# A change to a kernel

A Trainium2 kernel in raw Bass. Each change is traced through the code before it is run; then its result is given, and at the end why.

## The inputs

From the reference program:

~~~python
D_MODEL = 1024
BATCH = 1
SEQ = 256
DEPTH = 2
SSD_HEADS = 16
SSD_HEAD_DIM = 64
SSD_INNER = SSD_HEADS * SSD_HEAD_DIM
SSD_GROUPS = 2
SSD_STATE = 128
SSD_CONV = 4
SSD_CHUNK = 128
SSD_CONV_CH = SSD_INNER + 2 * SSD_GROUPS * SSD_STATE
DT_MIN = 1e-3
DT_MAX = 1e-1
SGU_WIDTH = 1024
SGU_GROUPS = 8
SGU_GROUP_DIM = SGU_WIDTH // SGU_GROUPS
SGU_CHUNK = 128
MLA_HEADS = 16
MLA_Q_RANK = 256
MLA_KV_RANK = 128
MLA_NOPE = 64
MLA_ROPE = 32
MLA_V = 64
MLA_QK = MLA_NOPE + MLA_ROPE
MLA_WIDTH = MLA_HEADS * MLA_V
ATTN_BLOCK = 128
ROPE_BASE = 10000.0
N_BRANCH = 3
IN_SSD = 2 * SSD_INNER + 2 * SSD_GROUPS * SSD_STATE + SSD_HEADS
IN_SGU = 2 * SGU_WIDTH
IN_MLA = MLA_Q_RANK + MLA_KV_RANK + MLA_ROPE
IN_GATE = N_BRANCH * D_MODEL
N_IN = IN_SSD + IN_SGU + IN_MLA + IN_GATE
FFN_DENSE = 2816
N_EXPERTS = 8
TOP_K = 2
FFN_EXPERT = 3584
N_DENSE = (DEPTH + 1) // 2
N_MOE = DEPTH // 2
EPS = 1e-6
LN_EPS = 1e-5
kernel_name = 'hybrid_ssd_sgu_mla_moe_block'
~~~

The reference program's inputs, by name, type and shape:

~~~text
x: float32 [1, 256, 1024]
mix_norm_g: float32 [2, 1024]
w_in: float32 [2, 1024, 8112]
conv_w: float32 [2, 4, 1536]
conv_b: float32 [2, 1536]
dt_bias: float32 [2, 16]
a_log: float32 [2, 16]
d_skip: float32 [2, 16]
ssd_norm_g: float32 [2, 1024]
sgu_ln_g: float32 [2, 1024]
sgu_ln_b: float32 [2, 1024]
sgu_w: float32 [2, 8, 128, 128]
sgu_b: float32 [2, 8, 128]
q_norm_g: float32 [2, 256]
w_uq: float32 [2, 256, 1536]
kv_norm_g: float32 [2, 128]
w_ukv: float32 [2, 128, 2048]
q_head_g: float32 [2, 96]
k_head_g: float32 [2, 96]
w_br_ssd: float32 [2, 1024, 1024]
w_br_sgu: float32 [2, 1024, 1024]
w_br_mla: float32 [2, 1024, 1024]
w_out: float32 [2, 1024, 1024]
ffn_norm_g: float32 [2, 1024]
ffn_w_gate: float32 [1, 1024, 2816]
ffn_w_up: float32 [1, 1024, 2816]
ffn_w_down: float32 [1, 2816, 1024]
router_w: float32 [1, 1024, 8]
moe_w_gate: float32 [1, 8, 1024, 3584]
moe_w_up: float32 [1, 8, 1024, 3584]
moe_w_down: float32 [1, 8, 3584, 1024]
~~~

## The kernel

This version passes the check below. Parts that the changes do not touch are left out, as marked.

~~~python
from contextlib import ExitStack
import concourse.bass as bass
from concourse import mybir
ALU = mybir.AluOpType
ACT = mybir.ActivationFunctionType
F32 = mybir.dt.float32
I32 = mybir.dt.int32
F32R = mybir.dt.float32r
AX = mybir.AxisListType
P = 128
NT = 2
D = 1024
KD = D // P
DEPTH = 2
HEADS = 16
HD = 64
QK = 96
NOPE = 64
HALF_ROPE = 16
CONV_CHUNKS = 12
TAPS = 4
EPS = 1e-6
LN_EPS = 1e-5
SCALE = QK ** -0.5
N = 512
SLOT = KD * N
FFN_DENSE = 2816
FFN_EXPERT = 3584
EXPERTS = 8
MAX_ITEMS = 11
ITEM_SLOTS = 16
C_Z, C_XBC, C_DT, C_U, C_V, C_LAT, C_GATE = 0, 1024, 2560, 2576, 3600, 4624, 5040
LAT = 416
LAT_DT = LAT + HEADS
ROWS = {}
_at = 0
for _name, _n in (("mix", 8), ("ffn", 8), ("conv_b", 12), ("conv_w", 48), ("ssd", 8), ("q", 2), ("kv", 1),
                  ("sgu_b", 8), ("ln_g", 8), ("ln_b", 8), ("q_head", 1), ("k_head", 1)):
    ROWS[_name] = _at
    _at += _n
N_ROWS = _at
CONST = {}
_at = 0
for _name, _n in (("ident", P), ("tri", P), ("before", P), ("slot", P), ("mask", 2 * P), ("cos", 2 * HALF_ROPE),
                  ("sin", 2 * HALF_ROPE), ("item", ITEM_SLOTS * EXPERTS), ("expert", ITEM_SLOTS * EXPERTS)):
    CONST[_name] = _at
    _at += _n
N_CONST = _at
def mixer_panels():
    out = [(f"xbc{n}", "in", C_XBC + N * n, N) for n in range(3)]
    out += [("lat", "in", C_LAT, LAT_DT)]
    out += [("u0", "in", C_U, N)]
    out += [("uq", "uq", 0, HEADS * QK), ("ukv", "ukv", 0, HEADS * 2 * HD)]
    out += [("u1", "in", C_U + N, N)]
    out += [(f"v{n}", "in", C_V + N * n, N) for n in range(2)]
    out += [(f"z{n}", "in", C_Z + N * n, N) for n in range(2)]
# ... lines 57 to 63 stand in the diff
    j = ["vec"] + [f"ht{t}{h}" for t in range(NT) for h in range(2)]
    j += [f"xbc{i}" for i in range(6)] + ["lat0", "lat1"]
    j += ["u00", "u01"]
    j += ["cs"] + [f"xt{t}{h}" for t in range(NT) for h in range(2)] + ["bt", "cb", "latT0", "latT1"]
    j += [f"q{t}{n}" for t in range(NT) for n in range(3)]
    j += [f"kv{t}{n}" for t in range(NT) for n in range(4)]
    j += ["u10", "u11"]
    j += ["st0", "st1", "yo0", "yo1"] + [f"rb0{q}" for q in range(4)]
    j += ["v00", "v01", "yd00", "yd01"] + [f"rb1{q}" for q in range(4)]
    j += ["v10", "v11", "yd10", "yd11"] + [f"z{n}{t}" for n in range(2) for t in range(NT)]
    j += ["wt0", "wt1", "lng0", "lng1", "lnb0", "lnb1"]
    j += closing("ssd")
# ... lines 76 to 82 stand in the diff
        elif i[1] == 3:
            j += [f"{i[0]}{t}" for t in range(NT)]
    j += [x for i in BOTH_GATES_FIRST[:4] for x in closing_part("mla", i)]
    j += ["mT00", "mT10"] + closing_part("mla", 4) + ["mT01", "mT11"]
    for h in range(2):
        j += [f"out{h}{t}" for t in range(NT)]
# ... lines 89 to 118 stand in the diff
    return bank
def bank_of(name):
    return BANK[name]
def closing_part(br, i):
    if i == 1:
        return [f"yT_{br}{t}{h}" for t in range(NT) for h in range(2)]
    what, n = (("gate", 0), None, ("br", 0), ("gate", 1), ("br", 1))[i]
    return [f"{what}_{br}{n}{t}" for t in range(NT)]
BOTH_GATES_FIRST = (0, 1, 3, 2, 4)
# ... lines 128 to 170 stand in the diff
MOE_RING = 7
DENSE_PANELS = [(c, min(N, FFN_DENSE - c)) for c in range(0, FFN_DENSE, N)]
MOE_PANELS = [(c, N) for c in range(0, FFN_EXPERT, N)]
LAYER_USES = len(PANELS) + 3 * len(DENSE_PANELS)
LAYER_FILLS = [len(range(s, LAYER_USES, RING)) for s in range(RING)]
assert 3 * len(MOE_PANELS) % MOE_RING == 0
ITEM_USES = 3 * len(MOE_PANELS) // MOE_RING
MIXER_HI_SLOTS = 4
MIXER_AHEAD = 3
HI_SLOTS = 6
AHEAD = 4
# ... lines 182 to 189 stand in the diff
    for job in JOBS:
        name, last = job[:-1], job[-1]
        if job.startswith("xbc"):
            n = int(last)
# ... lines 194 to 200 stand in the diff
        order += [(use_of[p], r) for p, r in now]
        before_job[job] = len(order)
    return order, before_job
MIXER_PIECES, NEEDED = piece_order()
assert len(MIXER_PIECES) == len(set(MIXER_PIECES)) == 4 * (len(PANELS) - len(WHOLE))
def pieces_used():
    used, counted = {}, 0
    for c, (use, r) in enumerate(MIXER_PIECES):
        name = PANELS[use][0]
        ends = name.startswith("xbc") and r % 2 or r == 3
        counted += not ends
        if not ends:
            used[c] = ("piece", counted)
        elif name.startswith("xbc"):
            used[c] = ("job", f"xbc{2 * int(name[3:]) + r // 2}")
        else:
            used[c] = ("job", name + "1")
    return used
USED = pieces_used()
class Split:
    def __init__(self, widths):
        n = len(widths)
        self.widths = widths
        self.order = [("gate", 0), ("up", 0)]
        for i in range(1, n):
            self.order += [("gate", i), ("up", i), ("down", i - 1)]
        self.order += [("down", n - 1)]
        self.at = {x: u for u, x in enumerate(self.order)}
        self.pieces = []
        self.first = []
        for u, (kind, i) in enumerate(self.order):
            self.first.append(len(self.pieces))
            step = D if kind == "down" else KD // 4 * widths[i]
            total = (widths[i] // P if kind == "down" else KD) * (D if kind == "down" else widths[i])
            self.pieces += [(u, o, step, o + step == total) for o in range(0, total, step)]
        self.first.append(len(self.pieces))
    def through(self, kind, i):
        return self.first[self.at[(kind, i)] + 1]
DENSE = Split([w for _, w in DENSE_PANELS])
MOE = Split([w for _, w in MOE_PANELS])
EARLY = 4
STRAIGHT = EXPERTS - 1
BLOCKS_MORE = MAX_ITEMS - EXPERTS
assert len(MOE.pieces) % HI_SLOTS == 0 and EARLY <= MOE.first[1]
SCATTER_BANKS = (6, 7, 1, 3)
MOE_SLOTS = (4, 5, 6, 2, 0, 1, 3)
SLOT_FREE_AFTER = {4: "yT_mla11", 5: "yT_mla11", 6: "br_mla11", 3: "out11"}
EACH_LAYER = {
    "squared": 2, "mean_made": 1, "rooted": 1, "normed": 2, "conv_made": 6, "silu_made": 6, "dt_neg": 1, "dt_log": 1,
    "a_exp": 1, "adt_made": 1, "tail_made": 1, "cs_exp": 2, "xs_made": 2, "xd_made": 1, "decay_made": 8, "mt_made": 8,
    "y_made": 4, "ysq_made": 4, "ymean_made": 1, "yroot_made": 1, "y_normed": 2, "y_scale_made": 1, "latsq_made": 2,
    "latmean_made": 1, "latroot_made": 1, "lat_normed": 2, "kv_copied": 8, "gated": 12, "hsq_made": 4, "hmean_made": 1,
    "hroot_made": 1, "hnorm_made": 3, "max_made": 12, "prob_made": 12, "o_made": 12, "var_made": 1, "vroot_made": 1,
    "v_normed": 2, "fsquared": 2, "fmean_made": 1, "frooted": 1, "frs_made": 1, "h_hi_made": 4, "h_lo_made": 4,
    "yT_hi_made": 16, "yT_lo_made": 4, "dt_exp": 1,
    "mixer_hi_made": len(MIXER_PIECES), "mixer_lo_made": len(MIXER_PIECES),
    "mixer_piece_used": sum(what == "piece" for what, _ in USED.values())}
# ... lines 258 to 273 left out
def hybrid_trunk(nc, A, out):
    with ExitStack() as ctx:
# ... lines 276 to 295 left out
        ps = ctx.enter_context(nc.psum_tensor("ps", [P, 8, N], F32))
# ... lines 297 to 337 left out
        gate, at = piece(at, NT, N)
# ... lines 339 to 353 left out
        items, at = piece(at, 8, ITEM_SLOTS * EXPERTS)
# ... lines 355 to 379 left out
        def by(ap, **kw):
            (n1, s1), = [(a, b) for a, b in kw.items()]
# ... lines 382 to 416 left out
        before = cst("before", P)
# ... lines 418 to 423 left out
        def spread(ap, n):
# ... lines 425 to 434 left out
        vec_in = sem("vec_in")
        vec_used = sem("vec_used")
        x_made = sem("x_made")
# ... lines 438 to 444 left out
        def local(name):
            s = sem(name)
            numbers.append(s.num)
            return s
        bank_full = local("bank_full")
# ... lines 450 to 453 left out
        S = {name: local(name) for name in (
            "squared", "mean_made", "rooted", "normed", "conv_made", "silu_made", "dt_neg", "dt_log", "a_exp",
            "adt_made", "tail_made", "cs_exp", "xs_made", "xd_made", "decay_made", "mt_made", "y_made", "ysq_made",
            "ymean_made", "yroot_made", "y_normed", "y_scale_made",
            "latsq_made", "latmean_made", "latroot_made", "lat_normed",
            "kv_copied", "gated", "hsq_made", "hmean_made", "hroot_made", "hnorm_made", "max_made",
# ... lines 460 to 474 left out
        def job_done(eng, name):
            L = layer[id(eng)]
            eng.wait_ge(bank_full, L * len(JOBS) + JOB[name] + 1)
        def keep_ahead(eng, name):
            if id(eng) in splitters and JOB[name] >= JOB["xbc0"]:
                splitters[id(eng)](NEEDED[name] + (MIXER_AHEAD if NEEDED[name] != NEEDED["q00"] or JOB[name] > JOB["q00"]
# ... lines 481 to 506 left out
        def given(eng, name):
            keep_ahead(eng, name)
            b = bank_of(name)
            L = layer[id(eng)]
            eng.wait_ge(bank_free[b], L * bank_uses[b] + BANK_USE[name] + 1)
# ... lines 512 to 539 left out
        def halves(name):
            return sorted(((t, hh) for t in range(NT) for hh in range(2)), key=lambda x: JOB[f"{name}{x[0]}{x[1]}"])
        def begin(eng, turn):
            eng.wait_ge(go, turn)
# ... lines 544 to 546 left out
        W = {"in": rows(A["w_in"]), "uq": rows(A["w_uq"]), "ukv": rows(A["w_ukv"]), "ssd": rows(A["w_br_ssd"]),
             "sgu": rows(A["w_br_sgu"]), "mla": rows(A["w_br_mla"]), "out": rows(A["w_out"])}
# ... lines 549 to 558 left out
        def _(sp):
# ... lines 560 to 562 left out
            for L in range(DEPTH):
                one = slice(L, L + 1)
                def panel(use):
# ... lines 566 to 589 left out
                for use in range(RING):
                    panel(use)
# ... lines 592 to 598 left out
                for use in range(RING, len(PANELS)):
                    panel(use)
# ... lines 601 to 613 left out
            moe_w = {kind: A[f"moe_w_{kind}"][0].rearrange("e (k p) n -> e p k n", p=P) for kind in ("gate", "up", "down")}
# ... lines 615 to 625 left out
            for e in range(EXPERTS):
                for u in range(len(MOE.order)):
                    s, n = moe_slot(u), u // MOE_RING
                    if e == 0 and n == 0 and s in SLOT_FREE_AFTER:
                        sp.wait_ge(bank_full, (DEPTH - 1) * len(JOBS) + JOB[SLOT_FREE_AFTER[s]] + 1)
# ... lines 631 to 668 left out
        def _(pe):
            turn = [0]
            unreleased = []
            claimed = []
            def bank(name):
                n, b = BANK_USE[name], bank_of(name)
                claimed.append(name)
# ... lines 676 to 681 left out
            def done(ins):
                claimed.remove(JOBS[turn[0]])
                turn[0] += 1
# ... lines 685 to 690 left out
            def turn_over(name, parts):
                b = bank(name)
# ... lines 693 to 703 left out
            def ffn(split, tiles, slot_of, lhs, acc, before, before_turn=None, before_down=None, past=0, in_first=None):
# ... lines 705 to 713 left out
                for c, (u, at_, n, ends) in enumerate(split.pieces):
# ... lines 715 to 723 left out
                    for t in range(tiles):
# ... lines 725 to 733 left out
                        else:
                            b = ps[:, (0 if kind == "gate" else 2) + t, 0:width]
# ... lines 736 to 747 left out
                    if ends:
                        unreleased.append((s, S["panel_done"], before["panel_done"] + panels_past + u + 1))
# ... lines 750 to 760 left out
            for L in range(DEPTH):
                layer[id(pe)] = L
                turn[0] = 0
                use = [0]
                def panel(name):
# ... lines 766 to 769 left out
                    if name in WHOLE:
# ... lines 771 to 778 left out
                def project(name, lhs, upto=4, between=None):
                    s, _, width = panel(name)
                    banks = [bank(f"{name}{t}") for t in range(NT)]
                    def quarters(first, end):
                        for r in range(first, end):
# ... lines 784 to 800 left out
                        if end == 4:
                            unreleased.append((s, bank_full, L * len(JOBS) + JOB[f"{name}1"] + 1))
                    quarters(0, upto)
                    return quarters
                def close_part(br, i, y, ready, between=None):
                    if i == 1:
                        for t in range(NT):
                            ready(t)
                            for hh in range(2):
                                turn_over(f"yT_{br}{t}{hh}",
                                          [y[:, t, c * P:(c + 1) * P] for c in range(4 * hh, 4 * hh + 4)])
                        return
                    what, n = (("gate", 0), None, ("br", 0), ("gate", 1), ("br", 1))[i]
                    if i == 2 and br == "ssd":
                        passed(pe, "yT_lo_made", 4)
                    elif i == 2:
                        for t in range(NT):
                            for hh in range(2):
                                given(pe, f"yT_{br}{t}{hh}")
                    project(f"{what}_{br}{n}", hsplit if what == "gate" else ssplit if br == "ssd" else ysplit,
# ... lines 821 to 829 left out
                done(pe.transpose(bank("vec")[:, 0:P], vec[:, :], ident))
# ... lines 831 to 839 left out
                for n in range(3):
                    s, _, _ = panel(f"xbc{n}")
                    for i in range(2):
                        b = bank(f"xbc{2 * n + i}")
# ... lines 844 to 854 left out
                    unreleased.append((s, bank_full, L * len(JOBS) + turn[0]))
# ... lines 856 to 859 left out
                b = bank("cs")
# ... lines 861 to 871 left out
                b = bank("cb")
# ... lines 873 to 881 left out
                s, w, _ = panel("uq")
                for t in range(NT):
                    given(pe, f"latT{t}")
                    for n in range(3):
                        b = bank(f"q{t}{n}")
# ... lines 887 to 891 left out
                unreleased.append((s, bank_full, L * len(JOBS) + turn[0]))
                s, w, _ = panel("ukv")
                for t in range(NT):
                    for n in range(4):
                        b = bank(f"kv{t}{n}")
# ... lines 897 to 899 left out
                unreleased.append((s, bank_full, L * len(JOBS) + turn[0]))
# ... lines 901 to 903 left out
                for g in range(2):
                    done(pe.matmul(bank(f"st{g}")[:], b_tok[:, g, :], xd[:, g * N:(g + 1) * N], start=True, stop=True))
                for g in range(2):
                    given(pe, f"st{g}")
                    done(pe.matmul(bank(f"yo{g}")[:], xc[:, 10 + g, P:2 * P], prev[:, g, :], start=True, stop=True))
                for c in range(NT):
                    for qd in range(4):
                        b = bank(f"rb{c}{qd}")
                        for i in range(4):
                            hh = 4 * qd + i
                            last = pe.matmul(b[:, i * P:(i + 1) * P], adt[:, c, hh:hh + 1].to_broadcast([P, P]), tri,
                                             start=True, stop=True)
                        done(last)
                    project(f"v{c}", hsplit)
                    passed(pe, "xs_made", c + 1)
                    for g in range(2):
                        passed(pe, "mt_made", 4 * c + 2 * g + 2)
                        b = bank(f"yd{c}{g}")
                        for i in range(8):
                            hh = 8 * g + i
                            last = pe.matmul(b[:, i * HD:(i + 1) * HD], mt[:, hh // 4, (hh % 4) * P:(hh % 4 + 1) * P],
                                             xs[:, c, hh * HD:(hh + 1) * HD], start=True, stop=True)
                        done(last)
                project("z0", hsplit)
                project("z1", hsplit)
                for i in range(2):
                    turn_over(f"wt{i}", [sgu_raw[:, g, :] for g in range(4 * i, 4 * i + 4)])
                for what, row in (("lng", "ln_g"), ("lnb", "ln_b")):
                    for hh in range(2):
                        b = bank(f"{what}{hh}")
                        for i in range(4):
                            r = ROWS[row] + 4 * hh + i
                            last = pe.matmul(b[:, i * P:(i + 1) * P], ident[:, r:r + 1].to_broadcast([P, P]), vec[:, :],
                                             start=True, stop=True)
                        done(last)
                pe.wait_ge(bank_full, L * len(JOBS) + turn[0])
                pe.sem_inc(vec_used, 1)
                for i in BOTH_GATES_FIRST:
                    close_part("ssd", i, xh, lambda t: passed(pe, "y_normed", t + 1))
                def turn_heads(w_no, name, src):
                    for t in range(NT):
                        passed(pe, "hnorm_made", t + 1 if w_no == 0 else 3)
                        for i in range(4):
                            turn_over(f"{name}{t}{i}",
                                      [src[:, t, hh * QK:(hh + 1) * QK] for hh in range(4 * i, 4 * i + 4)])
                def u_ready(t):
                    given(pe, f"mx{t}0")
                    given(pe, f"mx{t}1")
                turn_heads(0, "qT", q)
                given(pe, "wt0")
                given(pe, "wt1")
                for t in range(NT):
                    passed(pe, "v_normed", t + 1)
                    for hh in range(2):
                        b = bank(f"mx{t}{hh}")
                        for i in range(4):
                            g = 4 * hh + i
                            last = pe.matmul(b[:, i * P:(i + 1) * P], sgu_wT[:, g, :], vs[:, t, g * P:(g + 1) * P],
                                             start=True, stop=True)
                        done(last)
                rest_of = {"gate_sgu0": project("gate_sgu0", hsplit, 2)}
# ... lines 965 to 982 stand in the diff
                    blocks = t + 1
                    b = bank(f"{kind}{i}")
                    if kind == "sc":
                        keys = blocks * P
                        for j in range(nh):
                            last = pe.matmul(b[:, j * keys:(j + 1) * keys], qT[0:QK, h0 + j, t * P:(t + 1) * P],
                                             kT[0:QK, h0 + j, 0:keys], start=True, stop=True)
                    elif kind == "pt":
                        passed(pe, "prob_made", i + 1)
                        for j in range(4):
                            last = pe.transpose(b[:, j * P:(j + 1) * P], prob[:, i % 2, j * P:(j + 1) * P], ident)
                    else:
                        given(pe, f"pt{i}")
                        for j in range(nh):
                            for kb in range(blocks):
                                at = (j * blocks + kb) * P
# ... lines 999 to 1005 stand in the diff
                out0 = project("out0", hsplit, 2)
                turn_merged(1)
                out1 = project("out1", hsplit, 2)
                merged_split(1)
                out0(2, 4)
                release()
                def turn_x(hh):
                    for t in range(NT):
                        given(pe, f"out{hh}{t}")
                    for t in range(NT):
                        turn_over(f"ft{t}{hh}", [x[:, t, c * P:(c + 1) * P] for c in range(4 * hh, 4 * hh + 4)])
                out1(2, 3)
                turn_x(0)
                out1(3, 4)
                release()
                if L < 1:
                    pe.wait_ge(S["hT_lo_made"], 2)
                    def second_half(c):
                        if c == 0:
                            turn_x(1)
                        if c == 1:
                            pe.wait_ge(S["hT_lo_made"], 4)
                    ffn(DENSE, NT, dense_slot, hsplit, lambda t, half: ps[:, 4 + 2 * t + half], NOTHING,
                        in_first=second_half)
                    release()
            for hh in range(2):
                if hh:
                    turn_x(hh)
                for t in range(NT):
                    given(pe, f"ft{t}{hh}")
                for t in range(NT):
                    for kk in range(4 * hh, 4 * hh + 4):
                        last = pe.matmul(ps[:, 3 * t, 0:EXPERTS], htile(kk, t), r_w[:, kk, :],
                                         start=(kk == 0), stop=(kk == KD - 1))
            last.then_inc(S["logits"], 1)
            pe.wait_ge(S["lo_made"], DENSE_ADDS["lo_made"] + 2)
            stay_awake(12, w_hi[:, 0, :], 5)
            pe.wait_ge(S["chosen"], 1)
            E8 = EXPERTS
            pe.matmul(ps[:, 1, 0:E8], before, chosen[:, 0, :], start=True, stop=True)
            pe.matmul(ps[:, 1, E8:2 * E8], before, chosen[:, 1, :], start=True, stop=False)
            pe.matmul(ps[:, 1, E8:2 * E8], ones[:], chosen[:, 0, :], start=False, stop=True)
            pe.matmul(ps[:, 1, 2 * E8:3 * E8], ones[:], chosen[:, 0, :], start=True, stop=False)
            pe.matmul(ps[:, 1, 2 * E8:3 * E8], ones[:], chosen[:, 1, :], start=False, stop=True
                      ).then_inc(S["ranks"], 1)
            def gather(picks):
                pe.wait_ge(S["picked"], picks)
                for c in range(KD):
                    for t in range(NT):
                        last = pe.matmul(ps[:, 6 + c // 4, c % 4 * P:(c % 4 + 1) * P], fn[:, t, c * P:(c + 1) * P],
                                         pick[:, t, :], start=(t == 0), stop=(t == NT - 1))
                    if c % 4 == 3:
                        last.then_inc(S["gathered"], 1)
            def scatter(copied, placed):
                pe.wait_ge(S["y_copied"], copied)
                if placed:
# ... lines 1062 to 1100 left out
        def _(act):
# ... lines 1102 to 1105 left out
            def ffn(split, tiles, slot_of, wait_full, before, at_end=None, early=0, past=0, scale=None):
                made = [early]
                hidden_past = past * len(split.widths)
                def full(c, u, first):
                    if first:
# ... lines 1111 to 1114 left out
                for i, width in enumerate(split.widths):
                    ahead(split.through("gate", i) + AHEAD)
                    wait_panel(act, split, "gate", i, past, before)
# ... lines 1118 to 1135 left out
            for L in range(DEPTH):
# ... lines 1137 to 1230 left out
                    act.activation(by(key_sq, h=NOPE)[:, t * HEADS:(t + 1) * HEADS, :], by(k[:, t, :], h=QK)[:, :, 0:NOPE],
                                   ACT.Square).then_inc(S["hsq_made"], 1)
                for n in range(2):
                    for t in range(NT):
                        b = take(act, f"z{n}{t}")
                        if n:
                            passed(act, "y_made", t + 1)
                        give(f"z{n}{t}", act.activation(gate[:, t, :], b, ACT.Silu))
                for g in range(2):
                    for t in range(NT):
                        passed(act, "y_made", 2 * g + t + 1)
                        act.activation(xs[:, t, g * N:(g + 1) * N], xh[:, t, g * N:(g + 1) * N], ACT.Square,
                                       accum_out=ssg[:, t, g:g + 1]).then_inc(S["ysq_made"], 1)
                passed(act, "ymean_made", 1)
                act.activation(rsg, ssg, ACT.Sqrt).then_inc(S["yroot_made"], 1)
                passed(act, "var_made", 1)
                act.activation(lrs, lss, ACT.Sqrt).then_inc(S["vroot_made"], 1)
                passed(act, "hmean_made", 1)
                act.activation(ssh, ssh, ACT.Sqrt).then_inc(S["hroot_made"], 1)
                passed(act, "y_scale_made", 1)
                for t in range(NT):
                    for g in range(2):
                        cut = xh[:, t, g * N:(g + 1) * N]
                        ins = act.activation(cut, cut, ACT.Copy, scale=rsg[:, t, g:g + 1])
                        if g:
                            ins.then_inc(S["y_normed"], 1)
                gates = []
                def gate_panel(br, n):
                    if gates:
                        keep_ahead(act, f"br_{gates[-1]}1")
                        passed(act, "gated", 2 * len(gates))
                    gates.append(f"{br}{n}")
                    for t in range(NT):
                        b = take(act, f"gate_{br}{n}{t}")
                        give(f"gate_{br}{n}{t}", act.activation(gate[:, t, :], b, ACT.Sigmoid))
                gate_panel("ssd", 0)
                for t in range(NT):
                    for hh in range(2):
                        given(act, f"yT_ssd{t}{hh}")
                        cut = (slice(None), slice(4 * hh, 4 * hh + 4), slice(t * P, (t + 1) * P))
                        act.activation(ssd_hi[cut], yT[cut], ACT.Copy).then_inc(S["yT_hi_made"], 1)
                gate_panel("ssd", 1)
                for name, dst in (("qT", qT), ("kT", kT)):
                    for t in range(NT):
                        for i in range(4):
                            b = take(act, f"{name}{t}{i}")
                            if dst is kT and t == 0 and i == 0:
                                passed(act, "hnorm_made", 3)
                            to = dst[0:QK, 4 * i:4 * i + 4, t * P:(t + 1) * P]
                            if dst is qT:
                                give(f"{name}{t}{i}", act.activation(to, by(b[0:QK, :], h=P), ACT.Copy,
                                                                     scale=head_gain[0:QK, :]))
                            else:
                                copy_out(f"{name}{t}{i}", to, by(b[0:QK, :], h=P))
                def turned(name, dst, pairs):
                    for t, hh in pairs:
                        b = take(act, f"{name}{t}{hh}")
# ... lines 1288 to 1293 stand in the diff
                        keys = (t + 1) * P
                        keep_ahead(act, f"sc{i}")
                        passed(act, "max_made", i + 1)
                        for j in range(nh):
                            p_ = prob[:, i % 2, j * keys:(j + 1) * keys]
                            e_ = act.activation(p_, p_, ACT.Exp, bias=nmx[:, i % 2, j:j + 1],
                                                scale=q_scale[:, t, h0 + j:h0 + j + 1],
                                                accum_out=rsum[:, t, h0 + j:h0 + j + 1])
                        e_.then_inc(S["prob_made"], 1)
                    elif kind == "pt":
                        b = take(act, f"pt{i}")
# ... lines 1305 to 1312 stand in the diff
                turned("mT", hT_hi, halves("mT"))
                keep_ahead(act, "out10")
                def square_sums():
                    for t in range(NT):
                        given(act, f"out1{t}")
                        act.activation(fn[:, t, :], x[:, t, :], ACT.Square, accum_out=fss[:, t:t + 1]
                                       ).then_inc(S["fsquared"], 1)
                if L < 1:
                    def dense_full(u):
                        act.wait_ge(ring_full[dense_slot(u)], 16 * ((len(PANELS) + u) // RING + 1))
                    def split_half(hh):
                        for t in range(NT):
                            given(act, f"ft{t}{hh}")
                            cut = (slice(None), slice(4 * hh, 4 * hh + 4), slice(t * P, (t + 1) * P))
                            act.activation(hT_hi[cut], hT[cut], ACT.Copy).then_inc(S["hT_hi_made"], 1)
                    def lead_first(c):
                        u, at_, n, _ = DENSE.pieces[c]
                        lead(w_hi[:, c, 0:n], dense_slot(u), at_, n)
                    dense_full(0)
                    job_done(act, "mT11")
                    lead_first(0)
                    lead_first(1)
                    split_half(0)
                    job_done(act, "out01")
                    lead_first(2)
                    split_half(1)
                    lead_first(3)
                    square_sums()
                    passed(act, "fmean_made", 1)
                    act.activation(frs, fss, ACT.Sqrt).then_inc(S["frooted"], 1)
                    job_done(act, "out11")
                    passed(act, "frs_made", 1)
                    ffn(DENSE, NT, dense_slot, dense_full, NOTHING, early=EARLY, scale=frs)
            def lead_early(past, before):
                for c in range(EARLY):
                    panel, at_, n, _ = MOE.pieces[c]
                    hi_free(act, MOE, c, past, before)
                    lead(w_hi[:, c, 0:n], moe_slot(panel), at_, n)
            first = moe_slot(0)
            def lead_first(c):
                u, at_, n, _ = MOE.pieces[c]
                lead(w_hi[:, c, 0:n], moe_slot(u), at_, n)
            act.wait_ge(ring_full[first], 16 * (uses0[first] + 1))
            job_done(act, "mT11")
            lead_first(0)
            lead_first(1)
            job_done(act, "out01")
            lead_first(2)
            lead_first(3)
            square_sums()
            passed(act, "fmean_made", 1)
            act.activation(frs, fss, ACT.Sqrt).then_inc(S["frooted"], 1)
            def lead_tokens(made):
                act.wait_ge(S["xg_made"], made)
                act.activation(xg_hi[:], xg, ACT.Copy).then_inc(S["xg_hi_made"], 1)
            def place(turned, scattered):
                act.wait_ge(S["wpickT_full"], turned)
# ... lines 1370 to 1380 left out
            for e in range(STRAIGHT):
# ... lines 1382 to 1393 left out
                act.wait_ge(ring_full[first], 16 * ((e + 1) * ITEM_USES + uses0[first] + 1))
# ... lines 1395 to 1400 left out
            with act.Fori(STRAIGHT, n_items) as item:
# ... lines 1402 to 1410 left out
                with act.If(item < n_items - 1):
                    act.wait_ge(ring_full[first], item * (16 * ITEM_USES) + 16 * (uses0[first] + 1 + ITEM_USES))
# ... lines 1413 to 1419 left out
        def _(dve):
# ... lines 1421 to 1430 left out
            def ffn(split, tiles, slot_of, before, after=None, tokens=None, early=0, past=0, scale=None):
                made = [early]
                hidden_past, pieces_past = past * len(split.widths), past * len(split.pieces)
                def led(c, u, first):
# ... lines 1435 to 1462 left out
            def root_mean(sums, n, eps, signal):
                dve.tensor_scalar(sums, sums, 1.0 / n, eps, ALU.mult, ALU.add).then_inc(signal, 1)
            dve.wait_ge(const_in, 48)
            dve.wait_ge(setup_done, 4)
            for L in range(DEPTH):
# ... lines 1468 to 1489 left out
                for t in range(NT):
                    for hh in range(2):
                        b = take(dve, f"ht{t}{hh}")
                        give(f"ht{t}{hh}", dve.tensor_tensor(hT[:, 4 * hh:4 * hh + 4, t * P:(t + 1) * P], by(b, h=P),
                                                             spread(col("mix", 4 * hh, 4), P), ALU.mult))
# ... lines 1495 to 1563 left out
                for t in range(NT):
                    given(dve, f"xt{t}0")
                    given(dve, f"xt{t}1")
                    dve.tensor_tensor(by(xs[:, t, :], h=HD), by(xh[:, t, :], h=HD), spread(dtr[:, t, :], HD), ALU.mult
# ... lines 1568 to 1572 left out
                for t in range(NT):
                    b = take(dve, f"latT{t}")
                    give(f"latT{t}", dve.tensor_tensor(latT[:, :, t * P:(t + 1) * P], by(b[:, 0:3 * P], h=P),
                                                       spread(col("q", 0, 3), P), ALU.mult))
                passed(dve, "cs_exp", 2)
                passed(dve, "xs_made", 2)
                dve.tensor_tensor(by(xd, h=HD), by(xs[:, 0, :], h=HD), spread(decay, HD), ALU.mult
                                  ).then_inc(S["xd_made"], 1)
                for t in range(NT):
                    mark(dve.tensor_tensor(by(xh[:, t, :], h=HD), by(xh[:, t, :], h=HD), spread(heads_b[:, 2, :], HD),
# ... lines 1583 to 1599 left out
                for g in range(2):
                    b = take(dve, f"yo{g}")
                    give(f"yo{g}", dve.tensor_tensor(by(xd[:, g * N:(g + 1) * N], h=HD), by(b, h=HD),
                                                     spread(expcs[:, 8 * g:8 * g + 8], HD), ALU.mult))
# ... lines 1604 to 1632 left out
                for t in range(NT):
                    sums = k_scale[:, t * HEADS:(t + 1) * HEADS]
                    ins = dve.tensor_scalar(sums, sums, key_ss[:, t:t + 1], 1.0 / QK, ALU.add, ALU.mult)
# ... lines 1636 to 1639 left out
                for n in range(2):
                    for t in range(NT):
# ... lines 1642 to 1644 left out
                        dve.tensor_tensor(cut, cut, gate[:, t, :], ALU.mult).then_inc(S["y_made"], 1)
# ... lines 1646 to 1684 left out
                for t in range(NT):
                    for hh in range(2):
                        b = take(dve, f"yT_ssd{t}{hh}")
                        give(f"yT_ssd{t}{hh}", dve.tensor_tensor(yT[:, 4 * hh:4 * hh + 4, t * P:(t + 1) * P], by(b, h=P),
                                                                 spread(col("ssd", 4 * hh, 4), P), ALU.mult))
# ... lines 1690 to 1704 left out
                def merge(br, n):
                    for t in range(NT):
                        b = take(dve, f"br_{br}{n}{t}")
                        given(dve, f"gate_{br}{n}{t}")
                        cut = merged[:, t, n * N:(n + 1) * N]
                        if br == "ssd":
                            give(f"br_{br}{n}{t}", dve.tensor_tensor(cut, b, gate[:, t, :], ALU.mult))
                            given(dve, f"br_{br}{n}{t}")
                            dve.tensor_copy(small[:, 509:510], small[:, 510:511]).then_inc(S["gated"], 1)
                        else:
                            give(f"br_{br}{n}{t}", dve.tensor_tensor(gate[:, t, :], b, gate[:, t, :], ALU.mult))
                            given(dve, f"br_{br}{n}{t}")
                            dve.tensor_tensor(cut, cut, gate[:, t, :], ALU.add).then_inc(S["gated"], 1)
                def turn_keys():
# ... lines 1719 to 1723 left out
                    mark(dve.tensor_tensor(a[:, :, 0:NOPE], a[:, :, 0:NOPE], spread(k_scale, NOPE), ALU.mult))
                    rest_mixer(norm_pieces(1))
                    for t in range(NT):
                        ins = dve.tensor_tensor(by(k[:, t, :], h=QK)[:, :, NOPE:], repeat(key_pe[:, 1, t, :], HEADS),
                                                spread(k_scale[:, t * HEADS:(t + 1) * HEADS], 2 * HALF_ROPE), ALU.mult)
# ... lines 1729 to 1748 left out
                turned("yT_sgu", yT_hi, yT_lo, halves("yT_sgu"))
                for kind, i in attention_order():
                    if kind == "quarter":
                        if i[0].startswith("br") and i[1] == 3:
                            merge("sgu", int(i[0][-1]))
# ... lines 1754 to 1771 left out
                    else:
# ... lines 1773 to 1775 left out
                        give(f"o{i}", dve.tensor_tensor(by(o[:, t, h0 * HD:(h0 + nh) * HD], h=HD), by(b[:, 0:nh * HD], h=HD),
                                                        spread(rinv[:, t, h0:h0 + nh], HD), ALU.mult))
# ... lines 1778 to 1784 left out
                keep_ahead(dve, "out10")
# ... lines 1786 to 1790 left out
                def turned_x(hh):
                    for t in range(NT):
                        b = take(dve, f"ft{t}{hh}")
                        give(f"ft{t}{hh}", dve.tensor_tensor(hT[:, 4 * hh:4 * hh + 4, t * P:(t + 1) * P], by(b, h=P),
                                                             spread(col("ffn", 4 * hh, 4), P), ALU.mult))
# ... lines 1796 to 1805 left out
                if L < 1:
# ... lines 1807 to 1821 left out
                    ffn(DENSE, NT, dense_slot, NOTHING, early=EARLY, scale=frs)
# ... lines 1823 to 1879 left out
            def take_tokens(gathered):
                for hh in range(2):
                    dve.wait_ge(S["gathered"], gathered + hh + 1)
                    dve.tensor_tensor(xg[:, 4 * hh:4 * hh + 4, :], by(ps[:, 6 + hh], h=P), spread(col("ffn", 4 * hh, 4), P),
# ... lines 1884 to 1897 left out
            big, rank = items[:, 5, 0:E8], items[:, 5, E8:2 * E8]
            grid = [by(items[:, n, :], h=E8) for n in range(4)]
            expert_of = items[:, 4, 0:ITEM_SLOTS]
# ... lines 1901 to 1916 left out
            def list_second_blocks():
# ... lines 1918 to 1920 left out
                link(dve.tensor_reduce(items[:, 6, 0:1], big, AX.X, ALU.add))
                link(dve.tensor_scalar(items[:, 6, 0:1], items[:, 6, 0:1], float(EXPERTS), None, ALU.add))
                link(dve.tensor_copy(item_tab[0:1, 0:ITEM_SLOTS], expert_of[0:1, :]))
                dve.tensor_copy(item_tab[0:1, ITEM_SLOTS:ITEM_SLOTS + 1], items[0:1, 6, 0:1]).then_inc(routed, 1)
# ... lines 1925 to 2026 left out
~~~

## The check

Each version is built for the chip and then run in the instruction-level simulator with its race detector on. The run must end, and the outputs must be finite and agree with the reference within bounds. A version can fail by a data race, a semaphore race, a deadlock, NaN or inf, wrong values, a read of memory that it has not written, or a refusal by the build. The simulator fills memory that was never written with NaN and refuses most reads of bytes that still belong to an earlier tile.

## Change 1, to the kernel above

~~~diff
--- before.py
+++ after.py
@@ -57,7 +57,7 @@
     for b, br in enumerate(("ssd", "sgu", "mla")):
         gates = [(f"gate_{br}{n}", "in", C_GATE + D * b + N * n, N) for n in range(2)]
         sums = [(f"br_{br}{n}", br, N * n, N) for n in range(2)]
-        out += [gates[0], sums[0], gates[1], sums[1]] if br == "sgu" else gates + sums
+        out += gates + sums
     out += [(f"out{n}", "out", N * n, N) for n in range(2)]
     return out
 def psum_jobs():
@@ -76,7 +76,7 @@
     j += [f"qT{t}{i}" for t in range(NT) for i in range(4)]
     j += [f"mx{t}{h}" for t in range(NT) for h in range(2)]
     j += [f"kT{t}{i}" for t in range(NT) for i in range(4)]
-    j += closing_part("sgu", 1)
+    j += closing_part("sgu", 1) + closing_part("sgu", 0)
     for kind, i in attention_order():
         if kind != "quarter":
             j += [f"{kind}{i}"]
@@ -89,30 +89,27 @@
         j += [f"ft{t}{h}" for t in range(NT)]
     return j
 def claim_order():
-    early = [f"gate_sgu0{t}" for t in range(NT)]
-    spread = [f"{p}{t}" for p, first in SPREAD_FIRST.items() for t in range(NT)]
     out = []
     for name in JOBS:
-        if name == "kT00":
-            out += early
-        for p, first in SPREAD_FIRST.items():
+        for panel, first in CLAIMED_BEFORE.items():
             if name == first:
-                out += [f"{p}{t}" for t in range(NT)]
-        if name not in early + spread:
+                out += [f"{panel}{t}" for t in range(NT)]
+        if name[:-1] not in CLAIMED_BEFORE:
             out.append(name)
     return out
 def place_banks():
-    first, end = JOB["kT00"], JOB["gate_mla00"]
-    held = {"gate_sgu0": 0, "br_sgu0": 2, "gate_sgu1": 0, "br_sgu1": 2}
     bank, turn = {}, 0
     for name in CLAIMS:
-        if name[:-1] in held:
-            bank[name] = held[name[:-1]] + int(name[-1])
-        elif JOB[name] < first or JOB[name] >= end:
+        if name[:-1] in PANEL_BANKS:
+            bank[name] = PANEL_BANKS[name[:-1]] + int(name[-1])
+        elif JOB[name] >= JOB["out00"]:
             bank[name] = (JOB[name] - JOB["out00"]) % 8
+        elif name[:-1] in TURN_BANKS:
+            bank[name] = TURN_BANKS[name[:-1]]
+        elif JOB[name] < JOB["kT00"]:
+            bank[name] = (JOB[name] - JOB["kT00"] + 2) % 8
         elif name.startswith("kT"):
-            bank[name] = 2 + turn % 6
-            turn += 1
+            bank[name] = 2 + (JOB[name] - JOB["kT00"]) % 6
         else:
             bank[name] = 4 + turn % 4
             turn += 1
@@ -128,43 +125,42 @@
 def closing(br):
     return [x for i in BOTH_GATES_FIRST for x in closing_part(br, i)]
 GROUPS = [(0, 4 * q, 4) for q in range(4)] + [(1, 2 * q, 2) for q in range(8)]
-SPREAD = ("br_sgu0", "gate_sgu1", "br_sgu1")
+QUARTERS = ([("gate_sgu1", 0), ("gate_sgu1", 1)] + [("br_sgu0", r) for r in range(4)] + [("gate_sgu1", 2), ("gate_sgu1", 3)]
+            + [("br_sgu1", r) for r in range(4)] + [("gate_mla0", 0), ("gate_mla0", 1)])
 def attention_order():
     out = []
     for s in range(len(GROUPS) + 2):
         if s < len(GROUPS):
             out.append(("sc", s))
-        if s == 0:
-            out.append(("quarter", ("gate_sgu0", 3)))
-        if s >= 2:
-            out.append(("quarter", (SPREAD[(s - 2) // 4], (s - 2) % 4)))
+        out.append(("quarter", QUARTERS[s]))
         if 1 <= s <= len(GROUPS):
             out.append(("pt", s - 1))
         if s >= 2:
             out.append(("o", s - 2))
     return out
-def after_quarter():
-    out, waiting = {}, []
+def quarters_before():
+    out, waiting = {}, ()
     for kind, i in attention_order():
-        if kind != "quarter":
-            if waiting:
-                out[f"{kind}{i}"] = tuple(waiting)
-                waiting = []
-        elif i[1] < 3:
-            waiting.append(i)
-        else:
-            out[f"{i[0]}0"] = tuple(waiting) + (i,)
-            waiting = []
+        if kind == "quarter":
+            waiting += (i,)
+        if kind != "quarter" or i[1] == 3:
+            out[f"{i[0]}0" if kind == "quarter" else f"{kind}{i}"] = waiting
+            waiting = ()
     assert not waiting
     return out
 PANELS = mixer_panels()
 JOBS = psum_jobs()
 JOB = {name: i for i, name in enumerate(JOBS)}
 assert len(JOB) == len(JOBS)
-AFTER_QUARTER = after_quarter()
-SPREAD_FIRST = {p: next(name for name, qs in AFTER_QUARTER.items() if (p, 0) in qs) for p in SPREAD}
+SPREAD = ("gate_sgu0", "gate_sgu1", "br_sgu0", "br_sgu1", "gate_mla0")
+BEFORE = {"kT00": (("gate_sgu0", 0), ("gate_sgu0", 1)), "yT_sgu00": (("gate_sgu0", 2),), "gate_sgu00": (("gate_sgu0", 3),),
+          **quarters_before(), "gate_mla00": (("gate_mla0", 2), ("gate_mla0", 3))}
+CLAIMED_BEFORE = {panel: next(name for name, qs in BEFORE.items() if (panel, 0) in qs) for panel in SPREAD}
 CLAIMS = claim_order()
 assert sorted(CLAIMS) == sorted(JOBS)
+PANEL_BANKS = {"gate_sgu0": 0, "gate_sgu1": 2, "br_sgu0": 0, "br_sgu1": 0, "gate_mla0": 2, "gate_mla1": 0, "br_mla0": 2,
+               "br_mla1": 6}
+TURN_BANKS = {"mT0": 4, "mT1": 5}
 BANK = place_banks()
 BANK_USE = {name: sum(BANK[n] == BANK[name] for n in CLAIMS[:i]) for i, name in enumerate(CLAIMS)}
 RING = 3
@@ -182,8 +178,7 @@
 WHOLE = ("uq", "ukv")
 EARLY_PIECES = {"mT00": (("br_mla1", 0), ("br_mla1", 1)), "br_mla10": (("br_mla1", 2), ("br_mla1", 3)),
                 "mT01": (("out0", 0), ("out0", 1)), "out00": (("out1", 0), ("out1", 1), ("out0", 2), ("out0", 3)),
-                "ft00": (("out1", 2),), "out10": (("out1", 3),),
-                "kT00": (("gate_sgu0", 0), ("gate_sgu0", 1)), "yT_sgu00": (("gate_sgu0", 2),), **AFTER_QUARTER}
+                "ft00": (("out1", 2),), "out10": (("out1", 3),), **BEFORE}
 def piece_order():
     order, before_job = [], {}
     use_of = {p[0]: use for use, p in enumerate(PANELS)}
@@ -194,7 +189,7 @@
             now = [(f"xbc{n // 2}", 2 * (n % 2)), (f"xbc{n // 2}", 2 * (n % 2) + 1)]
         elif job in EARLY_PIECES:
             now = EARLY_PIECES[job]
-        elif last == "0" and name in use_of and name not in WHOLE + SPREAD + ("gate_sgu0",):
+        elif last == "0" and name in use_of and name not in WHOLE + SPREAD:
             now = [(name, r) for r in range(4)]
         else:
             now = []
@@ -965,18 +960,19 @@
                 turn_heads(1, "kT", k)
                 rest_of["gate_sgu0"](2, 3)
                 close_part("sgu", 1, u, u_ready)
+                rest_of["gate_sgu0"](3, 4)
                 for name in [f"{w}T{t}{i}" for w in "qk" for t in range(NT) for i in range(4)]:
                     given(pe, name)
                 for kind, i in attention_order():
                     if kind == "quarter":
                         name, r = i
+                        if name == "br_sgu0" and r == 0:
+                            for t in range(NT):
+                                for hh in range(2):
+                                    given(pe, f"yT_sgu{t}{hh}")
                         if r:
                             rest_of[name](r, r + 1)
                         else:
-                            if name == "br_sgu0":
-                                for t in range(NT):
-                                    for hh in range(2):
-                                        given(pe, f"yT_sgu{t}{hh}")
                             rest_of[name] = project(name, hsplit if name.startswith("gate") else ysplit, 1)
                         continue
                     t, h0, nh = GROUPS[i]
@@ -999,7 +995,8 @@
                                 last = pe.matmul(b[:, j * HD:(j + 1) * HD], probT[:, i % 2, at:at + P],
                                                  v[:, kb, h0 + j, :], start=(kb == 0), stop=(kb == blocks - 1))
                     done(last)
-                for i in BOTH_GATES_FIRST:
+                rest_of["gate_mla0"](2, 4)
+                for i in BOTH_GATES_FIRST[1:]:
                     close_part("mla", i, o, lambda t: passed(pe, "o_made", (4, 12)[t]),
                                (lambda r: turn_merged(0) if r == 1 else None) if i == 4 else None)
                 merged_split(0)
@@ -1288,6 +1285,7 @@
                         act.activation(dst[:, 4 * hh:4 * hh + 4, t * P:(t + 1) * P], by(b, h=P), ACT.Copy
                                        ).then_inc(S["yT_hi_made"], 1)
                 turned("yT_sgu", yT_hi, halves("yT_sgu"))
+                gate_panel("sgu", 0)
                 for kind, i in attention_order():
                     if kind == "sc":
                         t, h0, nh = GROUPS[i]
@@ -1305,8 +1303,8 @@
                         if i >= 2:
                             job_done(act, f"o{i - 2}")
                         copy_out(f"pt{i}", probT[:, i % 2, :], b)
-                    elif kind == "quarter" and i[0].startswith("gate") and i[1] == 3:
-                        gate_panel("sgu", int(i[0][-1]))
+                    elif i == ("gate_sgu1", 3):
+                        gate_panel("sgu", 1)
                 gate_panel("mla", 0)
                 turned("yT_mla", yT_hi, halves("yT_mla"))
                 gate_panel("mla", 1)
~~~

### Trace

1. Hunks in diff order.
   - `mixer_panels`: the sgu panels become gate0, gate1, br0, br1, which changes their ring slots.
   - `psum_jobs`: `gate_sgu00/01` now follow `yT_sgu`.
   - `claim_order`, `place_banks`: new PSUM bank map, anchored on `kT00` for early jobs.
   - `QUARTERS`, `quarters_before`, `BEFORE`, `PANEL_BANKS`, `TURN_BANKS`: piece order and banks.
   - `EARLY_PIECES`, `piece_order`: use `BEFORE` and the wider `SPREAD`.
   - PE: `gate_sgu0` quarter 3 comes before attention; `gate_mla0` starts inside attention and ends after it.
   - ACT: `gate_panel("sgu", 0)` before the loop, `("sgu", 1)` at `("gate_sgu1", 3)`.

2. Do the tables agree? `GROUPS` has 12 entries, so there are 14 steps. `QUARTERS` has 2+4+2+4+2 = 14. s=0,1 are `gate_sgu1` 0,1; s=2..5 are `br_sgu0`; s=6,7 are `gate_sgu1` 2,3; s=8..11 are `br_sgu1`; s=12,13 are `gate_mla0` 0,1. The last waiting quarter is taken by `o11`, so `assert not waiting` holds. First claims: `gate_sgu0` before kT00, `gate_sgu1` before sc1, `br_sgu0` before pt1, `br_sgu1` before pt7, `gate_mla0` before pt11. PE calls `project(name, ..., 1)` at exactly those places.

3. Does `claimed.remove(JOBS[turn[0]])` still match? `gate_sgu00/01` finish after `yT_sgu` by `rest_of["gate_sgu0"](3, 4)`. `br_sgu0` finishes at s=5, `gate_sgu1` at s=7, `br_sgu1` at s=11. `rest_of["gate_mla0"](2, 4)` comes after o11, where `BOTH_GATES_FIRST[:4]` begins with gate_mla0. The rest, `[1:]` = (1,3,2,4), matches. Panels are opened in the new `PANELS` order.

4. Ring of three: can SP stall for ever? Number gate_sgu0 U. br_sgu1 (U+3) reuses gate_sgu0's slot, gate_mla0 (U+4) gate_sgu1's, and gate_mla1 (U+5) br_sgu0's. gate_sgu1's last read is s=7, and its first successor piece is wanted at s=12. Relative piece numbers: gate_sgu1 0,1 are 0,1; br_sgu0 2..5; gate_sgu1's rest 6,7; br_sgu1 8..11; gate_mla0 12..15. With `MIXER_AHEAD = 3`, piece 12 is asked for at NEEDED 10, job pt8 at s=9, after gate_sgu1's end. The body of `release` is left out; the printed order leaves no cycle.

5. The four hi slots: piece n+2 needs piece n-2 used. Those pieces precede the asking job on PE, also at sc11 (13 needs 9, used at s=9) and pt11 (15 needs 11, whose job `br_sgu11` precedes pt11). Closed by PE issuing the same order as `MIXER_PIECES`.

6. Is `gate[:, t, :]` overwritten early? `passed(act, "gated", 2 * len(gates))` asks for 4 at sgu0, 6 at sgu1, 8 at mla0 and 10 at mla1. DVE merges sgu0 at s=5, ACT writes sgu1 at s=7; DVE merges sgu1 at s=11, ACT writes mla0 after the loop. For mla1, br_mla0 uses banks 2,3, last held by gate_mla0, so it is not blocked by gate_mla1 in 0,1. No cycle here.

7. Banks inside the mixer. gate_sgu0 takes 0,1; jobs before kT00 use `(JOB - JOB["kT00"] + 2) % 8`, so mx10 and mx11 occupy 0,1 and the claim waits for their reader, which nothing printed ties to kT. gate_sgu1 in 2,3 follows kT12, kT13, already waited for by `given`. br_sgu0 follows gate_sgu0, br_sgu1 follows br_sgu0, gate_mla0 follows gate_sgu1. mT takes 4,5, br_mla1 6,7 after yT_mla. out10, out11 sit at 4,5 after mT01, mT11, whose jobs are issued before `project("out1", hsplit, 2)`. All these are ordered by `bank_free`.

8. Which banks do the first jobs of a layer get? Jobs before kT00: vec 1, ht 4, xbc 6, lat 2, u0 2, cs 1, xt 4, bt and cb 2, latT 2, q 6, kv 8, u1 2, st and yo 4, rb0 4, v0 and yd0 4, rb1 4, v1 and yd1 4, z 4, wt 2, lng/lnb 4, closing ssd 12, qT 8, mx 4: 94 in all. From kT00 to out00: 8+4+2+36+6+2+4+2+2+2+2+2 = 72, so out00 is 166. Old bank of `vec`: (0-166) % 8 = 2. New: (0-94+2) % 8 = 4.

9. What else uses bank 4 before layer 1's `vec`? The dense FFN of layer 0: `lambda t, half: ps[:, 4 + 2 * t + half]`, so bank 4 is the accumulator of t=0, half 0. Bank 2 was the `up` bank for t=0: `ps[:, (0 if kind == "gate" else 2) + t, ...]`. The last `up` must be read before the hidden values exist and so before the last `down`; writing bank 2 afterwards was safe by that chain. The accumulator is read only after the last `down`.

10. Does anything hold PE? After the FFN come `release()`, which names `S["panel_done"]` (matmuls finished), then `turn[0] = 0` and `done(pe.transpose(bank("vec")[:, 0:P], vec[:, :], ident))`. `bank` waits only `if n:`, and `vec` is bank 4's first claim in the layer, so it has no bank wait; `bank_free[4]` counts mixer jobs only, and its last layer-0 use is out10 (166+4), which `turn_x` waited for before the accumulator existed. The FFN's banks are not in `JOBS`. The transpose reads `vec` and `ident`, not x, and `vec_used` was raised mid-layer, so its operand can be present early. The ht jobs (banks 5, 6, 7, 0) would need the new x, but `vec` does not.

11. So does PE write columns 0..127 of bank 4 while the evacuation of that accumulator is still due? On the printed lines nothing orders the two. The Trainium skill's PSUM page says a TensorE write against another engine's access to one bank and quadrant is a collision, not arbitrated. Lines 821 to 829 just before the transpose are left out; a wait on the layer's x there would close it, and cannot be assumed.

12. Weighing: piece order, gate reuse and ring order trace clean. The new unprotected access found on the printed lines is layer 1's `vec` transpose, moved from bank 2 to the FFN accumulator's bank 4 by the new anchor. It is reached on every run, and the race detector should name it before wrong values are compared. The forecast is a data race, tempered by the unprinted lines.

Verdict before the run: it fails with a data race (chance of passing: 42 in 100).

### Result

The version failed with a data race.

~~~text
PsumBankConflict: PSUM bank conflict (core 0): PE WRITE(ps) and the earlier DVE READ(ps) both use PSUM bank 4, partitions 0-31, and nothing orders them: the earlier instruction is DVE instruction #528 and engine PE is only synchronized with DVE instructions through #527.
Prior Instruction I-16310 : DVE TensorTensor wait:S[panel_done]>=18 out=[dt.float32@x_set:[[2048, 128], [1, 512]]] in=[dt.float32@ps_set+2048:[[4096, 128], [1, 512]], dt.float32@x_set:[[2048, 128], [1, 512]]] op=AluOpType.add  update:S[x_made]++1
Current Instruction I-4009 :  PE Matmult wait:S[vec_in]>=384 out=[dt.float32@ps_set+2048:[[4096, 128], [1, 128]]] in=[dt.float32@const_set:[[1088, 128], [1, 128]], dt.float32@vec_set:[[128, 128], [1, 128]]] start_tensor_calc=True stop_tensor_calc=True is_transpose=True tile_size=(128, 128) tile_position=(0, 0)  update:S[bank_full]++1
~~~

## Trying a fix

Steps 8 to 11 found it: PE's Matmult I-4009, the transpose waiting on vec_in>=384, writes bank 4 while DVE #528 still reads that accumulator; PE knows DVE only through #527. Restoring the out00 anchor for early jobs moves vec back to bank 2.

~~~diff
--- before.py
+++ after.py
@@ -108,5 +108,5 @@
             bank[name] = TURN_BANKS[name[:-1]]
         elif JOB[name] < JOB["kT00"]:
-            bank[name] = (JOB[name] - JOB["kT00"] + 2) % 8
+            bank[name] = (JOB[name] - JOB["out00"]) % 8
         elif name.startswith("kT"):
             bank[name] = 2 + (JOB[name] - JOB["kT00"]) % 6
~~~

out00 remains job 166, so all 94 jobs before kT00 regain their passing banks: vec 2, the ht jobs 3 to 6. qT10 and qT11 now precede gate_sgu0 in banks 0 and 1, and the kT banks stay as before. The panel order and new attention banks are kept. The remaining risk is a fault there that the early stop in layer 1 hid, such as a ring or piece wait in left-out lines; layer 0 already ran through them. Chance of passing: 88 in 100.

The patched version passed the check.

The run confirms that the early jobs, back on the `out00` anchor, meet no unordered access, and that the new attention order and its banks run to the end with agreeing values; nothing was run on a chip. The patch cures the reported fault by moving `vec` off the accumulator's bank, and adds no wait. It gives up one part of the change: the early jobs' rotation anchored on `kT00`.

## Why change 1 failed

A TensorE write and a VectorE access to one PSUM bank and quadrant must be ordered. The check enforces this, and the rule is on the Trainium skill's PSUM page. `bank_free` cannot supply the order here, because the FFN's banks are not in `JOBS`.

Before the change, `vec` stood in an `up` bank, which is read before the last `down` can run. The waits of that chain are left out.

A chip would be harmed whenever the two accesses meet: the page reports a hardware error and wrong reads, and an earlier write overwrites sums not yet read.

The trace in hindsight. The forecast before the first run was right, by the true cause. Steps 8 to 11 decided it, and their conclusion holds. Step 2 has one slip, on which the verdict does not rest: `gate_sgu0` is opened by `project("gate_sgu0", hsplit, 2)`, not with 1, though at the place it names. Step 11 rested on the left-out lines before the transpose, and the message settles that doubt. Step 4 also leaned on the unprinted body of `release`; the patched version keeps the same ring order and shows no deadlock there.

To carry over. When a PSUM bank map is re-anchored, recompute the banks of the first jobs and compare them with the banks that code outside the job table uses just before them. Where two meet, look for another wait that orders the accesses, because the job counters do not.
